# A change to a kernel

A Trainium2 kernel in Tile for eight cores. Each change is traced through the code before it is run; then its result is given, and at the end why.

## The inputs

From the reference program:

~~~python
D_MODEL = 1024
BATCH = 1
SEQ = 1024
DEPTH = 1
GLA_HEADS = 4
GLA_DK = 64
GLA_DV = 128
GLA_KEY = GLA_HEADS * GLA_DK
GLA_VAL = GLA_HEADS * GLA_DV
GLA_RANK = 16
GLA_TAU = 16.0
GLA_CHUNK = 64
SGU_HEADS = 4
SGU_CHUNK = 128
SGU_W = 512
SGU_DH = SGU_W // SGU_HEADS
CONV_GROUPS = 4
CONV_W = 512
CONV_K = 3
N_BRANCH = 3
D_FF = 2816
FFN_CONV_K = 3
EPS = 1e-6
IN_SPLITS = (GLA_KEY, GLA_KEY, GLA_VAL, GLA_VAL, GLA_RANK, SGU_W, SGU_W, CONV_W, CONV_W, CONV_W, N_BRANCH * D_MODEL)
IN_COLS = 2 * GLA_KEY + 2 * GLA_VAL + GLA_RANK + 2 * SGU_W + 3 * CONV_W + N_BRANCH * D_MODEL
kernel_name = 'hybrid_gla_sgu_shortconv_convffn'
_first_inputs = setup_float32
_narrow_inputs = setup_float32
~~~

The reference program's inputs, by name, type and shape, before any split over the cores:

~~~text
x: bfloat16 [1, 1024, 1024]
norm_mix: bfloat16 [1, 1024]
w_in: bfloat16 [1, 1024, 7184]
gla_w_alpha: bfloat16 [1, 16, 256]
gla_b_alpha: bfloat16 [1, 256]
gla_norm: bfloat16 [1, 512]
gla_w_out: bfloat16 [1, 512, 1024]
sgu_ln_g: bfloat16 [1, 512]
sgu_ln_b: bfloat16 [1, 512]
sgu_ws: bfloat16 [1, 4, 128, 128]
sgu_bs: bfloat16 [1, 4, 128]
sgu_w_out: bfloat16 [1, 512, 1024]
conv_w: bfloat16 [1, 3, 512]
conv_w_out: bfloat16 [1, 512, 1024]
w_o: bfloat16 [1, 1024, 1024]
norm_ffn: bfloat16 [1, 1024]
ffn_w_up: bfloat16 [1, 1024, 5632]
ffn_conv_w: bfloat16 [1, 3, 5632]
ffn_conv_b: bfloat16 [1, 5632]
ffn_w_down: bfloat16 [1, 2816, 1024]
norm_final: bfloat16 [1024]
~~~

## The kernel

This version passes the check below. Lines that stand in the diff are not repeated here, as marked.

~~~python
import numpy as np
import concourse.bass as bass
from concourse import mybir
from concourse.masks import make_identity
BF = mybir.dt.bfloat16
F32 = mybir.dt.float32
AF = mybir.ActivationFunctionType
ALU = mybir.AluOpType
AX = mybir.AxisListType
# ... lines 10 to 18 stand in the diff
    h = ("core_b", "hbm")
    return {
        "gla_w_alpha": (None, None, h),
        "gla_b_alpha": (None, h),
        "gla_norm": (None, h),
        "sgu_ln_g": (None, h),
        "sgu_ln_b": (None, h),
        "sgu_ws": (None, h, None, None),
        "sgu_bs": (None, h, None),
        "conv_w": (None, None, h),
    }
def kernel(tc, ins, outs):
    nc = tc.nc
    V, S, P, T, G = nc.vector, nc.scalar, nc.gpsimd, nc.tensor, nc.sync
# ... lines 33 to 41 stand in the diff
    with tc.sbuf_pool(name="sb", bufs=1) as sb, \
# ... lines 43 to 57 stand in the diff
        def big(name):
            return pa.tile([128, 512], F32, name=name, tag="A")
        def sml(shape, dt, name):
            return pb.tile(shape, dt, name=name, tag="B")
# ... lines 62 to 83 stand in the diff
        G.dma_start(out=wvs[:, :, 128:256], in_=w_in[:, :, bass.ds(hd * 128 + 2064, 128)])
# ... lines 85 to 136 stand in the diff
        for gv in range(2):
            for j in range(3):
                r0 = 8 + (gv * 3 + j) * 4
                w = FT[j]
                G.dma_start(out=pm2[r0:r0 + 3, 0:w],
                            in_=ins["ffn_conv_w"][0][:, bass.ds(pid * FC + DFF * gv + 128 * j, w)])
                G.dma_start(out=pm2[r0 + 3:r0 + 4, 0:w],
                            in_=ins["ffn_conv_b"][:, bass.ds(pid * FC + DFF * gv + 128 * j, w)])
# ... lines 145 to 217 stand in the diff
            stt = st([128, 2, 4], F32, "stt")
            gjunk = st([128, 128], BF, "gjunk")
            for i in range(4):
# ... lines 221 to 261 stand in the diff
            q_s = st([64, 8, 64], BF, "q_s")
            k_e = st([64, 8, 64], BF, "k_e")
            q_m = st([64, 8, 64], BF, "q_m")
            fl = lambda t: t[:].rearrange("p a b -> p (a b)")
            V.tensor_tensor(fl(k_s), k_b[:], enb[:], ALU.mult)
# ... lines 267 to 305 stand in the diff
                    T.matmul(phh[:, q, :], w[:, k, :], hTh[:, k, :], start=(q == 0 and k == 0), stop=(q == 1 and k == 7))
            chh = st([128, 2], F32, "chh")
            V.tensor_scalar(chh[:], phh[:, 0, :], hfm[:, 0:1], None, ALU.mult)
            pcv = st([128, 514], BF, "pcv")
            V.tensor_tensor(pcv[:, 0:2], phh[:, 1, :], chh[:], ALU.mult)
            pcc = proj("pcc", wcc)
            cc_b = st([128, 512], BF, "cc_b")
            S.activation(cc_b[:], pcc[:], AF.Copy)
            pcx = proj("pcx", wcx)
            V.tensor_tensor(pcv[:, 2:514], pcx[:], cc_b[:], ALU.mult)
            t1 = st([128, 512], BF, "t1")
            t2 = st([128, 512], BF, "t2")
            t3 = st([128, 512], BF, "t3")
# ... lines 319 to 353 stand in the diff
            T.matmul(pmx[:].rearrange("p (a b) -> p a b", a=4), ones[0:1, :],
# ... lines 355 to 389 stand in the diff
            xTo = st([128, 8, 128], BF, "xTo")
            S.activation(xTo[:], pxo[:], AF.Copy)
            pmp2 = sml([128, 32], BF, "pmp2")
# ... lines 393 to 436 stand in the diff
            x_a = [st([128, 3, 512], BF, f"x_a{h}") for h in range(2)]
            V.memset(x_a[0][96:128, 2, :], 0.0)
            V.memset(x_a[1][96:128, 2, :], 0.0)
            cw = [st([128, 512], BF, f"cw{t}") for t in range(6)]
            for h in range(2):
                rh = r_h[h][:].rearrange("p r (k t) -> p k r t", k=8)
                for j in range(3):
                    n = FT[j]
                    res = []
                    for gv in range(2):
                        t = gv * 3 + j
                        r0 = 8 + t * 4
                        p = big(f"pu{h}{t}")
                        for k in range(8):
                            T.matmul(p[0:n, :].rearrange("p (r t) -> p r t", r=8), wup[:, k, FC * gv + 128 * j:FC * gv + 128 * j + n],
                                     rh[:, k], start=(k == 0), stop=(k == 7))
                        S.activation(ub[t][0:n, 2 + 512 * h:514 + 512 * h], p[0:n, :], AF.Copy)
                        c = cw[t]
                        S.activation(c[0:n, :], p[0:n, :], AF.Identity, bias=prf[0:n, r0 + 3:r0 + 4],
                                     scale=prf[0:n, r0 + 2:r0 + 3])
                        V.scalar_tensor_tensor(c[0:n, :], ub[t][0:n, 1 + 512 * h:513 + 512 * h], prf[0:n, r0 + 1:r0 + 2],
                                               c[0:n, :], ALU.mult, ALU.add)
                        V.scalar_tensor_tensor(c[0:n, :], ub[t][0:n, 512 * h:512 + 512 * h], prf[0:n, r0:r0 + 1],
                                               c[0:n, :], ALU.mult, ALU.add)
# ... lines 461 to 466 stand in the diff
                pe = big(f"pe{h}")
                for k in range(4):
                    for q in range(2):
                        T.matmul(pe[64 * q:64 * q + 64, 128 * k:128 * k + 128], x2[h][:, 4 * q + k, :], ident[:],
                                 start=(k == 0), stop=False)
                for r in range(8):
                    for j in range(3):
                        n = FT[j]
                        for q in range(2):
# ... lines 476 to 489 stand in the diff
                    G.dma_start(out=out[512 * h:512 * h + 512, 512 * q:512 * q + 512].rearrange("(r t) f -> t r f", t=64),
                                in_=r_o[h][64 * q:64 * q + 64, :, :])
~~~

## The check

Each version is built for the chip and then run in the instruction-level simulator with its race detector on. The run must end, and the outputs must be finite and agree with the reference within bounds. A version can fail by a data race, a semaphore race, a deadlock, NaN or inf, wrong values, a read of memory that it has not written, or a refusal by the build. The simulator fills memory that was never written with NaN and refuses most reads of bytes that still belong to an earlier tile. Tile gives a tile its slot at its first write; tiles of one tag take their slots in the order in which the code first writes them, while other ready work may be reordered; a deadlock over slots is found when the kernel is built.

## Change 1, to the kernel above

~~~diff
--- before.py
+++ after.py
@@ -10,9 +10,11 @@
 GROUPS = [list(range(8))]
 EPS = 1e-6
 DFF = 2816
-EARLY = set("""xt xh xhn junk wvs wqk wsu wcc wcx wcb wg wgt hT v_t gv_t a_t gjunk aT q_b k_b sp cs eb enb
-k_s q_s k_e q_m kT sta s_b scm u_b cc_b pcv t1 t2 t3 th sg vn osq ost x_b0 x_b1 x_b2 x_g""".split())
-LATE = set("wdn ub x_a cw mg sq h2 fj fo".split())
+XS = set("xt xg gbc junk".split())
+EARLY = set("""xh wgt2 wgt1 wgt0 wvs wqk wsu wcc wcx wcb wg hT v_t gv_t a_t gjunk aT q_b k_b
+k_s q_s k_e q_m kT scm u_b cc_b pcv t1 t2 t3 th sg vn x_b0 x_b1 x_b2""".split())
+MID = set("x_g0 x_g1 x_g2 sta cs sp eb enb osq sgr".split())
+LATE = set("wdn ub x_a cw mg sq h2 xn fj fo".split())
 FC = 352
 FT = (128, 128, 96)
 def input_shard_spec():
@@ -33,9 +35,6 @@
     x = ins["x"][0]
     w_in = ins["w_in"][0].rearrange("(k p) c -> p k c", p=128)
     out = outs[0][0]
-    pid = G.partition_id()
-    hf = G.snap(pid // 4)
-    hd = G.snap(pid % 4)
     vpid = V.partition_id()
     vhf4 = V.snap((vpid // 4) * 4)
     vhd = V.snap(vpid % 4)
@@ -43,15 +42,19 @@
             tc.sbuf_pool(name="dy", bufs=1) as dy, \
             tc.psum_pool(name="pa", bufs=5) as pa, \
             tc.psum_pool(name="pb", bufs=3) as pb:
-        pos_e, pos_l = [0], [0]
+        pos_x, pos_e, pos_m, pos_l = [0], [20480], [0], [0]
         def at(cnt, shape, dt, name):
             n = int(np.prod(shape[1:])) * (2 if dt == BF else 4)
             t = dy.tile(shape, dt, name=name, offset=cnt[0])
             cnt[0] += (n + 31) // 32 * 32
             return t
         def st(shape, dt, name):
+            if name in XS:
+                return at(pos_x, shape, dt, name)
             if name in EARLY:
                 return at(pos_e, shape, dt, name)
+            if name in MID:
+                return at(pos_m, shape, dt, name)
             if name.rstrip("012345") in LATE:
                 return at(pos_l, shape, dt, name)
             return sb.tile(shape, dt, name=name)
@@ -62,22 +65,43 @@
         r_st = st([128, 8, 8], F32, "r_st")
         r_sm = st([64, 8, 128], F32, "r_sm")
         r_b = [st([128, 8, 64], BF, f"r_b{b}") for b in range(3)]
-        r_g = st([128, 8, 384], BF, "r_g")
+        r_g = [st([128, 8, 128], BF, f"r_g{b}") for b in range(3)]
         r_h = [st([128, 8, 512], BF, f"r_h{h}") for h in range(2)]
         r_a = [st([128, 8, 192], BF, f"r_a{h}") for h in range(2)]
         r_o = [st([128, 8, 512], BF, f"r_o{h}") for h in range(2)]
-        shared = [r_st, r_sm, *r_b, r_g, *r_h, *r_a, *r_o]
+        shared = [r_st, r_sm, *r_b, *r_g, *r_h, *r_a, *r_o]
+        scr = st([128, 4], F32, "scr")
+        V.memset(scr[:], 1.0)
+        idf = st([128, 128], F32, "idf")
+        make_identity(nc, idf[:])
+        ident = st([128, 128], BF, "ident")
+        V.tensor_copy(ident[:], idf[:])
+        ones = st([128, 128], BF, "ones")
+        V.memset(ones[:], 1.0)
+        S.activation(scr[:, 1:2], scr[:, 0:1], AF.Sqrt)
+        wout = [st([128, 4, 1024], BF, f"wo_{b}") for b in range(3)]
+        def wout_load(b, q):
+            nme = ("gla_w_out", "sgu_w_out", "conv_w_out")[b]
+            src = ins[nme][0].rearrange("(k p) c -> p k c", p=128)
+            G.dma_start(out=wout[b][:, 2 * q:2 * q + 2, :], in_=src[:, 2 * q:2 * q + 2, :])
+        gbc = st([128, 1024], BF, "gbc")
+        G.dma_start(out=gbc[:], in_=ins["norm_mix"][0].partition_broadcast(128))
+        pid = G.partition_id()
+        hf = G.snap(pid // 4)
+        hd = G.snap(pid % 4)
         xt = st([128, 4, 1024], BF, "xt")
         for i in range(4):
             G.dma_start(out=xt[:, i, :], in_=x[bass.ds(hf * 512 + 128 * i, 128), :])
         xh = st([2, 1024], BF, "xh")
-        S.dma_start(out=xh[:], in_=x[510:512, :])
-        pm1 = st([32, 128], BF, "pm1")
-        V.memset(pm1[:], 0.0)
-        S.dma_start(out=pm1[0:8, :], in_=ins["norm_mix"][0].rearrange("(k p) -> k p", p=128))
-        S.dma_start(out=pm1[8:9, :], in_=ins["gla_norm"][:, :])
-        S.dma_start(out=pm1[9:10, 0:64], in_=ins["gla_b_alpha"][:, :])
-        S.dma_start(out=pm1[10:13, :], in_=ins["conv_w"][0])
+        P.dma_start(out=xh[:], in_=x[510:512, :])
+        wgt = [st([128, 8, 256], BF, f"wgt{b}") for b in range(3)]
+        def wgt_load(b):
+            G.dma_start(out=wgt[b][:], in_=w_in[:, :, bass.ds(hd * 256 + 4112 + 1024 * b, 256)])
+        def wload(name, off):
+            t = st([128, 8, 128], BF, name)
+            G.dma_start(out=t[:], in_=w_in[:, :, bass.ds(hd * 128 + off, 128)])
+            return t
+        wgt_load(2)
         wvs = st([128, 8, 272], BF, "wvs")
         wqk = st([128, 8, 128], BF, "wqk")
         G.dma_start(out=wvs[:, :, 0:128], in_=w_in[:, :, bass.ds(hd * 128 + 512, 128)])
@@ -85,52 +109,41 @@
         G.dma_start(out=wvs[:, :, 256:272], in_=w_in[:, :, 1536:1552])
         G.dma_start(out=wqk[:, :, 0:64], in_=w_in[:, :, bass.ds(hd * 64, 64)])
         G.dma_start(out=wqk[:, :, 64:128], in_=w_in[:, :, bass.ds(hd * 64 + 256, 64)])
-        def wload(name, off):
-            t = st([128, 8, 128], BF, name)
-            G.dma_start(out=t[:], in_=w_in[:, :, bass.ds(hd * 128 + off, 128)])
-            return t
         wsu = wload("wsu", 1552)
+        pm1 = st([32, 128], BF, "pm1")
+        V.memset(pm1[:], 0.0)
+        P.dma_start(out=pm1[8:9, :], in_=ins["gla_norm"][:, :])
+        P.dma_start(out=pm1[9:10, 0:64], in_=ins["gla_b_alpha"][:, :])
+        P.dma_start(out=pm1[10:13, :], in_=ins["conv_w"][0])
         wal = st([16, 64], BF, "wal")
-        S.dma_start(out=wal[:], in_=ins["gla_w_alpha"][0])
+        P.dma_start(out=wal[:], in_=ins["gla_w_alpha"][0])
         ws_t = st([128, 128], BF, "ws_t")
-        S.dma_start(out=ws_t[:], in_=ins["sgu_ws"][0, 0])
+        P.dma_start(out=ws_t[:], in_=ins["sgu_ws"][0, 0])
         bs_t = st([1, 128], BF, "bs_t")
-        S.dma_start(out=bs_t[:], in_=ins["sgu_bs"][0])
+        P.dma_start(out=bs_t[:], in_=ins["sgu_bs"][0])
         lng = st([128, 128], BF, "lng")
-        S.dma_start(out=lng[:], in_=ins["sgu_ln_g"][0].partition_broadcast(128))
+        P.dma_start(out=lng[:], in_=ins["sgu_ln_g"][0].partition_broadcast(128))
         lnb = st([128, 128], BF, "lnb")
-        S.dma_start(out=lnb[:], in_=ins["sgu_ln_b"][0].partition_broadcast(128))
+        P.dma_start(out=lnb[:], in_=ins["sgu_ln_b"][0].partition_broadcast(128))
         wcc = wload("wcc", 3088)
         wcx = wload("wcx", 3600)
         wcb = wload("wcb", 2576)
         wg = wload("wg", 1024)
-        wgt = st([128, 8, 768], BF, "wgt")
-        for j in range(3):
-            G.dma_start(out=wgt[:, :, 256 * j:256 * j + 256],
-                        in_=w_in[:, :, bass.ds(hd * 768 + 4112 + 256 * j, 256)])
+        wgt_load(1)
+        wgt_load(0)
         hfm_d = nc.inline_tensor(np.repeat(np.array([0, 0, 0, 0, 1, 1, 1, 1], np.float32)[:, None], 128, 1), name="hfm_d")
         hfm = st([128, 1], F32, "hfm")
         G.dma_start(out=hfm[:], in_=hfm_d[bass.ds(pid, 1), :].rearrange("a p -> p a"))
         xo = st([128, 1024], BF, "xo")
         G.dma_start(out=xo[0:64, :], in_=x[bass.ds(pid * 64, 64), :])
         G.dma_start(out=xo[64:128, :], in_=x[bass.ds(pid * 64 + 512, 64), :])
-        wout = []
-        for b, nme in enumerate(("gla_w_out", "sgu_w_out", "conv_w_out")):
-            t = st([128, 4, 1024], BF, f"wo_{b}")
-            wout.append(t)
         for b in (2, 1, 0):
-            nme = ("gla_w_out", "sgu_w_out", "conv_w_out")[b]
-            src = ins[nme][0].rearrange("(k p) c -> p k c", p=128)
             for q in range(2):
-                G.dma_start(out=wout[b][:, 2 * q:2 * q + 2, :], in_=src[:, 2 * q:2 * q + 2, :])
+                wout_load(b, q)
         wo = st([128, 8, 1024], BF, "wo")
         src = ins["w_o"][0].rearrange("(k p) c -> p k c", p=128)
         for q in range(4):
             G.dma_start(out=wo[:, 2 * q:2 * q + 2, :], in_=src[:, 2 * q:2 * q + 2, :])
-        wup = st([128, 8, 704], BF, "wup")
-        src = ins["ffn_w_up"][0].rearrange("(k p) c -> p k c", p=128)
-        for gv in range(2):
-            G.dma_start(out=wup[:, :, FC * gv:FC * gv + FC], in_=src[:, :, bass.ds(pid * FC + DFF * gv, FC)])
         pm2 = st([32, 128], BF, "pm2")
         V.memset(pm2[:], 0.0)
         G.dma_start(out=pm2[0:8, :], in_=ins["norm_ffn"][0].rearrange("(k p) -> k p", p=128))
@@ -145,73 +158,97 @@
         gF = st([128, 512], BF, "gF")
         for q in range(2):
             G.dma_start(out=gF[64 * q:64 * q + 64, :], in_=ins["norm_final"][512 * q:512 * q + 512].partition_broadcast(64))
-        idf = st([128, 128], F32, "idf")
-        make_identity(nc, idf[:])
-        ident = st([128, 128], BF, "ident")
-        V.tensor_copy(ident[:], idf[:])
-        ones = st([128, 128], BF, "ones")
-        V.memset(ones[:], 1.0)
+        wup = st([128, 8, 704], BF, "wup")
+        src = ins["ffn_w_up"][0].rearrange("(k p) c -> p k c", p=128)
+        for gv in range(2):
+            G.dma_start(out=wup[:, :, FC * gv:FC * gv + FC], in_=src[:, :, bass.ds(pid * FC + DFF * gv, FC)])
         pair = st([128, 128], F32, "pair")
-        V.tensor_copy(pair[:], idf[:])
-        V.tensor_copy(pair[0:64, 64:128], idf[0:64, 0:64])
-        V.tensor_copy(pair[64:128, 0:64], idf[64:128, 64:128])
+        P.tensor_copy(pair[:], idf[:])
+        P.tensor_copy(pair[0:64, 64:128], idf[0:64, 0:64])
+        P.tensor_copy(pair[64:128, 0:64], idf[64:128, 64:128])
         upper = st([128, 128], BF, "upper")
         P.affine_select(out=upper[:], in_=ones[:], pattern=[[1, 128]], compare_op=ALU.is_ge, fill=0.0,
                         base=0, channel_multiplier=-1)
         cmask = st([128, 128], BF, "cmask")
-        V.tensor_copy(cmask[:], upper[:])
-        V.memset(cmask[0:64, 64:128], 0.0)
+        P.tensor_copy(cmask[:], upper[:])
+        P.memset(cmask[0:64, 64:128], 0.0)
         rmask = st([64, 8, 64], BF, "rmask")
         V.memset(rmask[:], 1.0)
         V.memset(rmask[:, :, 0:1], 0.0)
         ones8 = st([64, 8], F32, "ones8")
         V.memset(ones8[:], 1.0)
-        pmp = sml([128, 32], BF, "pmp")
-        T.transpose(pmp[:], pm1[:], ident[0:32, 0:32])
-        prm = st([128, 32], F32, "prm")
-        V.tensor_copy(prm[:], pmp[:])
-        gnh = st([128, 1], F32, "gnh")
-        V.tensor_scalar(gnh[:], prm[:, 8:9], 0.5, None, ALU.mult)
-        nba = st([128, 1], F32, "nba")
-        V.tensor_scalar(nba[:], prm[:, 9:10], -1.0, None, ALU.mult)
-        with tc.collective(replica_groups=GROUPS, shared_outs=[t[:] for t in shared], sems=12) as cc:
+        mhalf = st([128, 4], F32, "mhalf")
+        V.memset(mhalf[:], -0.5)
+        with tc.collective(replica_groups=GROUPS, shared_outs=[t[:] for t in shared], sems=14) as cc, \
+                tc.manual_schedule(engines={mybir.EngineType.PE, mybir.EngineType.Activation, mybir.EngineType.SP}):
             sems = list(cc.sems)
             def xchg(dst, src_ap, **kw):
                 sem = sems.pop(0)
                 inc = cc.remote_dma_broadcast_einops(dst, src_ap, remote_sem=sem, **kw)
                 cc.wait_inc(sem, inc, acquire=[dst])
+            wrm = sml([128, 512], F32, "wrm")
+            for i in range(40):
+                T.matmul(wrm[:, 0:128], ident[:], ident[:], start=(i == 0), stop=(i == 39))
             ss = st([128, 4], F32, "ss")
             rs = st([128, 4], F32, "rs")
             junk = st([128, 1024], BF, "junk")
-            xn = xt
+            xg = st([128, 4, 1024], BF, "xg")
             hT = st([128, 8, 512], BF, "hT")
-            for g in range(2):
-                pts = [sml([128, 4, 256], BF, f"pt{g}{q}") for q in range(2)]
-                for i in (2 * g, 2 * g + 1):
+            dg = [st([128, 128], BF, f"dg{i}") for i in range(4)]
+            for i in range(4):
+                if i == 1:
+                    V.scalar_tensor_tensor(xg[:, i, :], xt[:, i, :], 1.0, xt[:, i, :], ALU.mult, ALU.mult,
+                                           accum_out=ss[:, i:i + 1])
+                else:
                     S.activation(junk[:], xt[:, i, :], AF.Square, accum_out=ss[:, i:i + 1])
-                    S.activation(rs[:, i:i + 1], ss[:, i:i + 1], AF.Sqrt, bias=EPS, scale=1.0 / 1024)
-                    V.reciprocal(rs[:, i:i + 1], rs[:, i:i + 1])
-                    V.tensor_scalar(xn[:, i, :], xt[:, i, :], rs[:, i:i + 1], None, ALU.mult)
-                    for k in range(8):
-                        T.transpose(pts[k // 4][:, k % 4, 128 * (i - 2 * g):128 * (i - 2 * g) + 128],
-                                    xn[:, i, 128 * k:128 * k + 128], ident[:])
-                for k in range(8):
-                    dst = hT[:, k, 256 * g:256 * g + 256]
-                    if k % 2:
-                        S.activation(dst, pts[k // 4][:, k % 4, :], AF.Copy, scale=prm[:, k:k + 1])
+                S.activation(rs[:, i:i + 1], ss[:, i:i + 1], AF.Sqrt, bias=EPS, scale=1.0 / 1024)
+                V.tensor_tensor(xg[:, i, :], xt[:, i, :], gbc[:], ALU.mult)
+                V.reciprocal(rs[:, i:i + 1], rs[:, i:i + 1])
+                V.tensor_scalar(dg[i][:], ident[:], rs[:, i:i + 1], None, ALU.mult)
+                for q in range(2):
+                    pt = big(f"pt{i}{q}")
+                    for k in range(4):
+                        T.matmul(pt[:, 128 * k:128 * k + 128], xg[:, i, 512 * q + 128 * k:512 * q + 128 * k + 128], dg[i][:],
+                                 start=(k == 0), stop=(k == 3))
+                    dst = hT[:, 4 * q:4 * q + 4, 128 * i:128 * i + 128]
+                    if q:
+                        V.tensor_copy(dst, pt[:].rearrange("p (a b) -> p a b", a=4))
                     else:
-                        V.tensor_scalar(dst, pts[k // 4][:, k % 4, :], prm[:, k:k + 1], None, ALU.mult)
+                        S.activation(dst, pt[:].rearrange("p (a b) -> p a b", a=4), AF.Copy)
             hs = st([2, 1], F32, "hs")
             S.activation(junk[0:2, :], xh[:], AF.Square, accum_out=hs[:])
             S.activation(hs[:], hs[:], AF.Sqrt, bias=EPS, scale=1.0 / 1024)
+            S.activation(scr[:, 2:3], scr[:, 0:1], AF.Gelu_apprx_tanh)
             V.reciprocal(hs[:], hs[:])
-            xhn = st([2, 1024], BF, "xhn")
-            V.tensor_scalar(xhn[:], xh[:], hs[:], None, ALU.mult)
-            ph = sml([128, 8, 2], BF, "ph")
+            V.tensor_tensor(xh[:], xh[:], gbc[0:2, :], ALU.mult)
+            dgh = st([2, 2], BF, "dgh")
+            V.tensor_scalar(dgh[:], ident[0:2, 0:2], hs[:], None, ALU.mult)
+            def proj(name, w, lo=0):
+                p = big(name)
+                for k in range(8):
+                    T.matmul(p[:], w[:, k, lo:lo + 128], hT[:, k, :], start=(k == 0), stop=(k == 7))
+                return p
+            x_g = [None] * 3
+            def gates(b):
+                x_g[b] = st([128, 8, 2, 64], BF, f"x_g{b}")
+                for j in range(2):
+                    p = proj(f"pg{b}{j}", wgt[b], 128 * j)
+                    S.activation(x_g[b][:, :, j, :], p[:].rearrange("p (s t) -> p s t", s=8), AF.Tanh, scale=0.5)
+                xchg(r_g[b][:], x_g[b][:].rearrange("p s j t -> p s (j t)"), rearrange="R p S f -> S p R f")
+            gates(2)
+            pmp = sml([128, 32], BF, "pmp")
+            T.transpose(pmp[:], pm1[:], ident[0:32, 0:32])
+            prm = st([128, 32], F32, "prm")
+            V.tensor_copy(prm[:], pmp[:])
+            gnh = st([128, 1], F32, "gnh")
+            V.tensor_scalar(gnh[:], prm[:, 8:9], 0.5, None, ALU.mult)
+            nba = st([128, 1], F32, "nba")
+            V.tensor_scalar(nba[:], prm[:, 9:10], -1.0, None, ALU.mult)
+            ph = sml([128, 8, 2], F32, "ph")
             for k in range(8):
-                T.transpose(ph[:, k, :], xhn[:, 128 * k:128 * k + 128], ident[0:2, 0:2])
+                T.matmul(ph[:, k, :], xh[:, 128 * k:128 * k + 128], dgh[:], start=(k == 0), stop=(k == 7))
             hTh = st([128, 8, 2], BF, "hTh")
-            V.tensor_tensor(hTh[:], ph[:], prm[:, 0:8].unsqueeze(2).to_broadcast([128, 8, 2]), ALU.mult)
+            V.tensor_copy(hTh[:], ph[:])
             v_t = st([128, 4, 128], BF, "v_t")
             gv_t = st([128, 4, 128], BF, "gv_t")
             a_t = st([128, 4, 16], BF, "a_t")
@@ -221,41 +258,43 @@
                 p = big(f"pv{i}")
                 for k in range(8):
                     T.matmul(p[:, 0:272], hT[:, k, 128 * i:128 * i + 128], wvs[:, k, :], start=(k == 0), stop=(k == 7))
+                V.tensor_copy(a_t[:, i, :], p[:, 256:272])
                 V.tensor_copy(v_t[:, i, :], p[:, 0:128])
-                V.tensor_copy(a_t[:, i, :], p[:, 256:272])
                 S.activation(gv_t[:, i, :], p[:, 128:256], AF.Gelu_apprx_tanh, accum_out=stt[:, 0, i:i + 1])
                 V.scalar_tensor_tensor(gjunk[:], gv_t[:, i, :], 1.0, gv_t[:, i, :], ALU.mult, ALU.mult,
                                        accum_out=stt[:, 1, i:i + 1])
             xchg(r_st[:], stt[:].rearrange("p a b -> p (a b)"), repeat="R p f -> S p R f")
-            pa_t = sml([16, 512], BF, "pa_t")
-            for i in range(4):
-                T.transpose(pa_t[:, 128 * i:128 * i + 128], a_t[:, i, :], ident[:])
-            aT = st([16, 512], BF, "aT")
-            V.tensor_copy(aT[:], pa_t[:])
-            pz = sml([64, 512], F32, "pz")
-            T.matmul(pz[:], wal[:], aT[:], start=True, stop=True)
-            pqk = big("pqk")
-            for k in range(8):
-                T.matmul(pqk[:], wqk[:, k, :], hT[:, k, :], start=(k == 0), stop=(k == 7))
+            pqk = proj("pqk", wqk)
             q_b = st([64, 512], BF, "q_b")
             k_b = st([64, 512], BF, "k_b")
             S.activation(q_b[:], pqk[0:64, :], AF.Copy, scale=0.125)
             V.tensor_copy(k_b[:], pqk[64:128, :])
+            pa_t = sml([16, 512], BF, "pa_t")
+            for i in range(4):
+                T.transpose(pa_t[:, 128 * i:128 * i + 128], a_t[:, i, :], ident[:])
+            aT = st([16, 512], BF, "aT")
+            V.tensor_copy(aT[:], pa_t[:])
+            psu = proj("psu", wsu)
+            pz = sml([64, 512], F32, "pz")
+            T.matmul(pz[:], wal[:], aT[:], start=True, stop=True)
+            u_b = st([128, 512], BF, "u_b")
+            S.activation(u_b[:], psu[:], AF.Gelu_apprx_tanh)
             sp = st([64, 512], F32, "sp")
             S.activation(sp[:], pz[:], AF.Softplus, bias=nba[0:64, :], scale=-1.0)
+            S.activation(scr[:, 3:4], scr[:, 0:1], AF.Exp)
             cs = st([64, 8, 64], F32, "cs")
             V.tensor_tensor_scan(cs[:].rearrange("p a b -> p (a b)"), rmask[:].rearrange("p a b -> p (a b)"),
                                  sp[:], 0.0, ALU.mult, ALU.add)
+            pcu = st([64, 9], F32, "pcu")
+            V.memset(pcu[:, 0:1], 0.0)
+            V.tensor_tensor_scan(pcu[:, 1:9], ones8[:], cs[:, :, 63], 0.0, ALU.mult, ALU.add)
             eb = st([64, 512], BF, "eb")
             enb = st([64, 512], BF, "enb")
             csf = cs[:].rearrange("p a b -> p (a b)")
             S.activation(enb[:], csf, AF.Exp, scale=1.0 / 16)
-            S.activation(eb[:], csf, AF.Exp, scale=-1.0 / 16)
             dec = st([64, 8], F32, "dec")
             S.activation(dec[:], cs[:, :, 63], AF.Exp, scale=-1.0 / 16)
-            pcu = st([64, 9], F32, "pcu")
-            V.memset(pcu[:, 0:1], 0.0)
-            V.tensor_tensor_scan(pcu[:, 1:9], ones8[:], cs[:, :, 63], 0.0, ALU.mult, ALU.add)
+            S.activation(eb[:], csf, AF.Exp, scale=-1.0 / 16)
             pex = st([64, 8], F32, "pex")
             S.activation(pex[:], pcu[:, 0:8], AF.Exp, scale=-1.0 / 16)
             k_s = st([64, 8, 64], BF, "k_s")
@@ -267,39 +306,6 @@
             V.tensor_tensor(k_e[:], k_s[:], dec[:].unsqueeze(2).to_broadcast([64, 8, 64]), ALU.mult)
             V.tensor_tensor(fl(q_s), q_b[:], eb[:], ALU.mult)
             V.tensor_tensor(q_m[:], q_s[:], pex[:].unsqueeze(2).to_broadcast([64, 8, 64]), ALU.mult)
-            pke = sml([128, 4, 64], BF, "pke")
-            for i in range(4):
-                T.transpose(pke[:, i, :], k_e[:, 2 * i:2 * i + 2, :].rearrange("p a b -> p (a b)"), ident[0:64, 0:64])
-            kT = st([128, 4, 64], BF, "kT")
-            V.tensor_copy(kT[:], pke[:])
-            pst = [sml([64, 4, 128], F32, f"pst{p}") for p in range(2)]
-            for i in range(4):
-                for p in range(2):
-                    T.matmul(pst[p][:, i, :], kT[64 * p:64 * p + 64, i, :], v_t[64 * p:64 * p + 64, i, :],
-                             start=(i == 0), stop=(i == 3))
-            sta = st([64, 9, 128], F32, "sta")
-            V.memset(sta[:, 0, :], 0.0)
-            for n in range(8):
-                V.scalar_tensor_tensor(sta[:, n + 1, :], sta[:, n, :], dec[:, n:n + 1], pst[n % 2][:, n // 2, :],
-                                       ALU.mult, ALU.add)
-            xchg(r_sm[:], sta[:, 8, :], repeat="R p f -> S p R f")
-            s_b = st([64, 8, 128], BF, "s_b")
-            P.tensor_copy(s_b[:], sta[:, 0:8, :])
-            psc = big("psc")
-            for i in range(4):
-                T.matmul(psc[:, 128 * i:128 * i + 128], k_s[:, 2 * i:2 * i + 2, :].rearrange("p a b -> p (a b)"),
-                         q_s[:, 2 * i:2 * i + 2, :].rearrange("p a b -> p (a b)"), start=(i == 0), stop=(i == 3))
-            scm = st([128, 4, 128], BF, "scm")
-            V.scalar_tensor_tensor(scm[:], psc[:].rearrange("p (a b) -> p a b", a=4), 3.0e38,
-                                   cmask[:].unsqueeze(1).to_broadcast([128, 4, 128]), ALU.min, ALU.mult)
-            def proj(name, w, lo=0):
-                p = big(name)
-                for k in range(8):
-                    T.matmul(p[:], w[:, k, lo:lo + 128], hT[:, k, :], start=(k == 0), stop=(k == 7))
-                return p
-            psu = proj("psu", wsu)
-            u_b = st([128, 512], BF, "u_b")
-            S.activation(u_b[:], psu[:], AF.Gelu_apprx_tanh)
             phh = sml([128, 2, 2], F32, "phh")
             for q, w in enumerate((wcc, wcx)):
                 for k in range(8):
@@ -319,35 +325,59 @@
             V.tensor_scalar(t1[:], pcv[:, 2:514], prm[:, 12:13], None, ALU.mult)
             V.scalar_tensor_tensor(t2[:], pcv[:, 1:513], prm[:, 11:12], t1[:], ALU.mult, ALU.add)
             V.scalar_tensor_tensor(t3[:], pcv[:, 0:512], prm[:, 10:11], t2[:], ALU.mult, ALU.add)
+            pke = sml([128, 4, 64], BF, "pke")
+            for i in range(4):
+                T.transpose(pke[:, i, :], k_e[:, 2 * i:2 * i + 2, :].rearrange("p a b -> p (a b)"), ident[0:64, 0:64])
+            kT = st([128, 4, 64], BF, "kT")
+            V.tensor_copy(kT[:], pke[:])
             pcb = proj("pcb", wcb)
+            pst = [sml([64, 4, 128], F32, f"pst{p}") for p in range(2)]
+            for i in range(4):
+                for p in range(2):
+                    T.matmul(pst[p][:, i, :], kT[64 * p:64 * p + 64, i, :], v_t[64 * p:64 * p + 64, i, :],
+                             start=(i == 0), stop=(i == 3))
+            sta = st([64, 9, 128], F32, "sta")
+            V.memset(sta[:, 0, :], 0.0)
+            for n in range(8):
+                V.scalar_tensor_tensor(sta[:, n + 1, :], sta[:, n, :], dec[:, n:n + 1], pst[n % 2][:, n // 2, :],
+                                       ALU.mult, ALU.add)
+            xchg(r_sm[:], sta[:, 8, :], repeat="R p f -> S p R f")
+            s_b = st([64, 8, 128], BF, "s_b")
+            P.tensor_copy(s_b[:], sta[:, 0:8, :])
+            psc = big("psc")
+            for i in range(4):
+                T.matmul(psc[:, 128 * i:128 * i + 128], k_s[:, 2 * i:2 * i + 2, :].rearrange("p a b -> p (a b)"),
+                         q_s[:, 2 * i:2 * i + 2, :].rearrange("p a b -> p (a b)"), start=(i == 0), stop=(i == 3))
+            scm = st([128, 4, 128], BF, "scm")
+            V.scalar_tensor_tensor(scm[:], psc[:].rearrange("p (a b) -> p a b", a=4), 3.0e38,
+                                   cmask[:].unsqueeze(1).to_broadcast([128, 4, 128]), ALU.min, ALU.mult)
             x_b = [st([128, 512], BF, f"x_b{b}") for b in range(3)]
             V.tensor_tensor(x_b[2][:], pcb[:], t3[:], ALU.mult)
             def a2a(b):
                 xchg(r_b[b][:], x_b[b][:].rearrange("p (s t) -> p s t", s=8), rearrange="R p S t -> S p R t")
             a2a(2)
-            pgo = proj("pgo", wg)
-            th = st([128, 512], BF, "th")
-            S.activation(th[:], pgo[:], AF.Tanh, scale=0.5)
-            sg = st([128, 512], BF, "sg")
-            V.scalar_tensor_tensor(sg[:], th[:], 1.0, pgo[:], ALU.add, ALU.mult)
-            pws = sml([128, 128], BF, "pws")
-            T.transpose(pws[:], ws_t[:], ident[:])
-            wsT = st([128, 128], BF, "wsT")
-            V.tensor_tensor(wsT[:], pws[:], upper[:], ALU.mult)
             lst = st([128, 8], F32, "lst")
             V.tensor_reduce(lst[:], r_st[:, bass.ds(vhf4, 4), :].rearrange("p r c -> p c r"), AX.X, ALU.add)
             V.tensor_scalar(lst[:], lst[:], 1.0 / 512, None, ALU.mult)
             lvr = st([128, 4], F32, "lvr")
             V.tensor_tensor(lvr[:], lst[:, 0:4], lst[:, 0:4], ALU.mult)
             V.tensor_tensor(lvr[:], lst[:, 4:8], lvr[:], ALU.subtract)
-            V.tensor_scalar(lvr[:], lvr[:], 0.0, None, ALU.max)
-            S.activation(lvr[:], lvr[:], AF.Sqrt, bias=EPS)
-            V.reciprocal(lvr[:], lvr[:])
+            V.tensor_scalar(lvr[:], lvr[:], 0.0, EPS, ALU.max, ALU.add)
+            P.tensor_tensor(lvr[:], lvr[:], mhalf[:], ALU.pow)
             vn = st([128, 4, 128], BF, "vn")
             for i in range(4):
                 V.tensor_scalar(vn[:, i, :], gv_t[:, i, :], lst[:, i:i + 1], lvr[:, i:i + 1], ALU.subtract, ALU.mult)
             V.tensor_tensor(vn[:], vn[:], lng[:].unsqueeze(1).to_broadcast([128, 4, 128]), ALU.mult)
             V.tensor_tensor(vn[:], vn[:], lnb[:].unsqueeze(1).to_broadcast([128, 4, 128]), ALU.add)
+            pws = sml([128, 128], BF, "pws")
+            T.transpose(pws[:], ws_t[:], ident[:])
+            wsT = st([128, 128], BF, "wsT")
+            V.tensor_tensor(wsT[:], pws[:], upper[:], ALU.mult)
+            pgo = proj("pgo", wg)
+            th = st([128, 512], BF, "th")
+            S.activation(th[:], pgo[:], AF.Tanh, scale=0.5)
+            sg = st([128, 512], BF, "sg")
+            V.scalar_tensor_tensor(sg[:], th[:], 1.0, pgo[:], ALU.add, ALU.mult)
             pmx = big("pmx")
             for i in range(4):
                 T.matmul(pmx[:, 128 * i:128 * i + 128], vn[:, i, :], wsT[:], start=(i == 0), stop=False)
@@ -355,35 +385,26 @@
                      bs_t[:].unsqueeze(1).to_broadcast([1, 4, 128]), start=False, stop=True)
             V.tensor_tensor(x_b[1][:], pmx[:], u_b[:], ALU.mult)
             a2a(1)
+            smb = st([64, 128], BF, "smb")
+            V.tensor_scalar(smb[:].unsqueeze(1), r_sm[:, bass.ds(vhd, 1), :], hfm[0:64, 0:1], None, ALU.mult)
             po = big("po")
             for i in range(4):
                 T.matmul(po[:, 128 * i:128 * i + 128], v_t[:, i, :], scm[:, i, :], start=(i == 0), stop=False)
             for n in range(1, 8):
                 T.matmul(po[:, 64 * n:64 * n + 64], s_b[:, n, :], q_s[:, n, :], start=False, stop=False)
-            smb = st([64, 128], BF, "smb")
-            V.tensor_scalar(smb[:].unsqueeze(1), r_sm[:, bass.ds(vhd, 1), :], hfm[0:64, 0:1], None, ALU.mult)
             T.matmul(po[:], smb[:], fl(q_m), start=False, stop=True)
             osq = st([128, 512], BF, "osq")
             S.activation(osq[:], po[:], AF.Square)
-            pos = big("pos")
-            T.matmul(pos[:], ones[:], osq[:], start=True, stop=True)
-            ost = st([128, 512], F32, "ost")
-            S.activation(ost[:], pos[:], AF.Sqrt, bias=EPS, scale=1.0 / 128)
-            V.reciprocal(ost[:], ost[:])
-            V.tensor_tensor(ost[:], sg[:], ost[:], ALU.mult)
-            V.scalar_tensor_tensor(x_b[0][:], po[:], gnh[:, 0:1], ost[:], ALU.mult, ALU.mult)
-            a2a(0)
-            x_g = dy.tile([128, 8, 6, 64], BF, name="x_g", offset=0)
-            for j in range(6):
-                p = proj(f"pg{j}", wgt, 128 * j)
-                S.activation(x_g[:, :, j, :], p[:].rearrange("p (s t) -> p s t", s=8), AF.Tanh, scale=0.5)
-            xchg(r_g[:], x_g[:].rearrange("p s j t -> p s (j t)"), rearrange="R p S f -> S p R f")
-            wdn = [st([128, 8, 1024], BF, f"wdn{j}") for j in range(3)]
-            src = ins["ffn_w_down"][0].rearrange("(r q) n -> q r n", q=FC)
-            for j in range(3):
-                for q in range(4):
-                    G.dma_start(out=wdn[j][0:FT[j], 2 * q:2 * q + 2, :],
-                                in_=src[128 * j:128 * j + FT[j], 2 * q:2 * q + 2, :])
+            gates(1)
+            pos = sml([128, 4], F32, "pos")
+            for i in range(4):
+                T.matmul(pos[:, i:i + 1], osq[:, 128 * i:128 * i + 128], ones[:, 0:1], start=(i == 0), stop=(i == 3))
+            ov = st([128, 4], F32, "ov")
+            V.tensor_scalar(ov[:], pos[:], 1.0 / 128, EPS, ALU.mult, ALU.add)
+            P.tensor_tensor(ov[:], ov[:], mhalf[:], ALU.pow)
+            odg = st([128, 4, 128], BF, "odg")
+            for i in range(4):
+                V.tensor_scalar(odg[:, i, :], ident[:], ov[:, i:i + 1], None, ALU.mult)
             pxo = sml([128, 8, 128], BF, "pxo")
             for k in range(8):
                 T.transpose(pxo[:, k, :], xo[:, 128 * k:128 * k + 128], ident[:])
@@ -393,44 +414,75 @@
             T.transpose(pmp2[:], pm2[:], ident[0:32, 0:32])
             prf = st([128, 32], F32, "prf")
             V.tensor_copy(prf[:], pmp2[:])
-            x2 = []
-            for h in range(2):
-                py = [None] * 3
-                for b in (2, 1, 0):
-                    py[b] = big(f"py{h}{b}")
-                    for m in range(8):
-                        for d in range(4):
-                            T.matmul(py[b][:, 64 * m:64 * m + 64], wout[b][:, d, 128 * m:128 * m + 128],
-                                     r_b[b][:, 4 * h + d, :], start=(m == 0 and d == 0), stop=(m == 7 and d == 3))
-                mg = [st([128, 512], BF, f"mg{h}{b}") for b in range(3)]
-                gall = r_g[:].rearrange("p r f -> p (r f)")
-                for b in (2, 1, 0):
-                    o = (4 * h * 6 + 8 * b) * 64
-                    V.scalar_tensor_tensor(mg[b][:], gall[:, o:o + 512], 1.0, py[b][:], ALU.add, ALU.mult)
-                V.tensor_tensor(mg[2][:], mg[2][:], mg[1][:], ALU.add)
-                V.tensor_tensor(mg[0][:], mg[2][:], mg[0][:], ALU.add)
-                pc = big(f"pc{h}")
+            nfb = st([128, 8], BF, "nfb")
+            V.tensor_copy(nfb[:], pmp2[:, 0:8])
+            por = sml([128, 512], F32, "por")
+            for i in range(4):
+                T.matmul(por[:, 128 * i:128 * i + 128], ones[:], odg[:, i, :], start=(i == 0), stop=(i == 3))
+            sgr = st([128, 512], BF, "sgr")
+            V.tensor_tensor(sgr[:], sg[:], por[:], ALU.mult)
+            V.scalar_tensor_tensor(x_b[0][:], po[:], gnh[:, 0:1], sgr[:], ALU.mult, ALU.mult)
+            a2a(0)
+            gates(0)
+            S.activation(scr[:, 1:2], scr[:, 0:1], AF.Sqrt)
+            py = {}
+            mg = {}
+            x2, h2, xn = [], [], []
+            def yproj(h, b):
+                p = big(f"py{h}{b}")
+                for m in range(8):
+                    for d in range(4):
+                        T.matmul(p[:, 64 * m:64 * m + 64], wout[b][:, d, 128 * m:128 * m + 128],
+                                 r_b[b][:, 4 * h + d, :], start=(m == 0 and d == 0), stop=(m == 7 and d == 3))
+                t = st([128, 512], BF, f"mg{h}{b}")
+                V.scalar_tensor_tensor(t[:], r_g[b][:, 4 * h:4 * h + 4, :].rearrange("p r f -> p (r f)"), 1.0, p[:],
+                                       ALU.add, ALU.mult)
+                mg[h, b] = t
+            def w_o(h):
+                V.tensor_tensor(mg[h, 0][:], mg[h, 2][:], mg[h, 0][:], ALU.add)
+                pc = sml([128, 512], F32, f"pc{h}")
                 for m in range(8):
                     for k in range(8):
                         T.matmul(pc[:, 64 * m:64 * m + 64], wo[:, k, 128 * m:128 * m + 128],
-                                 mg[0][:, 64 * k:64 * k + 64], start=(m == 0 and k == 0), stop=(m == 7 and k == 7))
+                                 mg[h, 0][:, 64 * k:64 * k + 64], start=(m == 0 and k == 0), stop=(m == 7 and k == 7))
                 xx = st([128, 8, 64], BF, f"x2{h}")
                 V.scalar_tensor_tensor(xx[:], pc[:].rearrange("p (a b) -> p a b", a=8), 0.5,
                                        xTo[:, :, 64 * h:64 * h + 64], ALU.mult, ALU.add)
                 x2.append(xx)
                 sq = st([128, 8, 64], BF, f"sq{h}")
                 S.activation(sq[:], xx[:], AF.Square)
+                xnn = st([128, 8, 64], BF, f"xn{h}")
+                V.tensor_tensor(xnn[:], xx[:], nfb[:].unsqueeze(2).to_broadcast([128, 8, 64]), ALU.mult)
+                return sq, xnn
+            def normx(h, sq, xnn):
                 pn = sml([128, 64], F32, f"pn{h}")
                 for k in range(8):
                     T.matmul(pn[:], ones[:], sq[:, k, :], start=(k == 0), stop=(k == 7))
                 sd = st([128, 64], F32, f"sd{h}")
                 S.activation(sd[:], pn[:], AF.Sqrt, bias=EPS, scale=1.0 / 1024)
-                h2 = st([128, 8, 64], BF, f"h2{h}")
                 V.reciprocal(sd[:], sd[:])
-                V.tensor_tensor(h2[:], xx[:], sd[:].unsqueeze(1).to_broadcast([128, 8, 64]), ALU.mult)
-                xchg(r_h[h][:], h2[:].rearrange("p a b -> p (a b)"), repeat="R p f -> S p R f")
-            for k in range(8):
-                V.tensor_scalar(wup[:, k, :], wup[:, k, :], prf[:, k:k + 1], None, ALU.mult)
+                t = st([128, 8, 64], BF, f"h2{h}")
+                V.tensor_tensor(t[:], xnn[:], sd[:].unsqueeze(1).to_broadcast([128, 8, 64]), ALU.mult)
+                xchg(r_h[h][:], t[:].rearrange("p a b -> p (a b)"), repeat="R p f -> S p R f")
+            yproj(0, 2)
+            yproj(0, 1)
+            V.tensor_tensor(mg[0, 2][:], mg[0, 2][:], mg[0, 1][:], ALU.add)
+            yproj(0, 0)
+            yproj(1, 2)
+            a = w_o(0)
+            yproj(1, 1)
+            V.tensor_tensor(mg[1, 2][:], mg[1, 2][:], mg[1, 1][:], ALU.add)
+            normx(0, *a)
+            yproj(1, 0)
+            a = w_o(1)
+            normx(1, *a)
+            S.activation(scr[:, 2:3], scr[:, 0:1], AF.Silu)
+            wdn = [st([128, 8, 1024], BF, f"wdn{j}") for j in range(3)]
+            src = ins["ffn_w_down"][0].rearrange("(r q) n -> q r n", q=FC)
+            for q in range(4):
+                for j in range(3):
+                    G.dma_start(out=wdn[j][0:FT[j], 2 * q:2 * q + 2, :],
+                                in_=src[128 * j:128 * j + FT[j], 2 * q:2 * q + 2, :])
             ub = [st([128, 2 + 1024], BF, f"ub{t}") for t in range(6)]
             for t in range(6):
                 V.memset(ub[t][:, 0:2], 0.0)
@@ -461,6 +513,8 @@
                         res.append(c)
                     S.activation(res[0][0:n, :], res[0][0:n, :], AF.Silu)
                     V.tensor_tensor(x_a[h][0:n, j, :], res[0][0:n, :], res[1][0:n, :], ALU.mult)
+                if h:
+                    S.activation(scr[:, 1:2], scr[:, 0:1], AF.Sqrt)
                 xchg(r_a[h][:].rearrange("p r (j t) -> p r j t", j=3),
                      x_a[h][:].rearrange("p j (s t) -> p j s t", s=8), rearrange="R p j S t -> S p R j t")
             for h in range(2):
@@ -476,14 +530,13 @@
                             T.matmul(pe[64 * q:64 * q + 64, :], r_a[h][0:n, r, 64 * j:64 * j + 64],
                                      wdn[j][0:n, r, 512 * q:512 * q + 512], start=False, stop=(r == 7 and j == 2))
                 fs = st([128, 1], F32, f"fs{h}")
-                fj = st([128, 512], BF, f"fj{h}")
-                S.activation(fj[:], pe[:], AF.Square, accum_out=fs[:])
+                fo = st([128, 512], BF, f"fo{h}")
+                S.activation(fo[:], pe[:], AF.Square, accum_out=fs[:])
                 pf = sml([128, 1], F32, f"pf{h}")
                 T.matmul(pf[:], pair[:], fs[:], start=True, stop=True)
                 fr = st([128, 1], F32, f"fr{h}")
                 S.activation(fr[:], pf[:], AF.Sqrt, bias=EPS, scale=1.0 / 1024)
                 V.reciprocal(fr[:], fr[:])
-                fo = st([128, 512], BF, f"fo{h}")
                 V.scalar_tensor_tensor(fo[:], pe[:], fr[:, 0:1], gF[:], ALU.mult, ALU.mult)
                 xchg(r_o[h][:], fo[:], repeat="R p f -> S p R f")
                 for q in range(2):
~~~

### Trace

1. Inventory, in diff order.
 - Name sets: new XS and MID, revised EARLY and LATE, with counters `pos_x, pos_e, pos_m, pos_l = [0], [20480], [0], [0]`.
 - `pid`, `hf` and `hd` move below the `gbc` load.
 - `r_g` becomes three [128, 8, 128] tiles. `scr`, `gbc` and three `wgt` tiles are new.
 - Small loads move from S to P. Masks move from V to P. `mhalf` is new.
 - `sems=14`, and `manual_schedule` covers PE, Activation and SP.
 - The norm and its transpose become matmuls against `dg`, as does the halo against `dgh`.
 - `gates(b)` is split out. QKV, SGU, conv and state are reordered. LN and GLA rsqrt use `ALU.pow` on P, with `odg`/`por`.
 - The merge becomes `yproj`/`w_o`/`normx`. `wup` scaling is replaced by `nfb`. `fj` goes, and `fo` serves as scratch.

2. Low `dy` bytes. XS: `gbc` 0–2048, `xt` 2048–10240, `junk` 10240–12288, `xg` 12288–20480, which meets the start of `pos_e` exactly. MID, in call order: `x_g2` 0–2048, `sp` to 4096, `cs` to 6144, `eb` to 7168, `enb` to 8192, `sta` to 12800, `osq` to 13824, `x_g1` to 15872, `sgr` to 16896, `x_g0` to 18944. MID stays below EARLY. Does `x_g2` overwrite `gbc` while it is needed? The last `gbc` read is `V.tensor_tensor(xh[:], xh[:], gbc[0:2, :], ALU.mult)`, traced before `gates(2)`. Tile tracks that release. The last `xt`, `xg` and `junk` uses also precede `sp`.

3. EARLY: `xh` 2048, `wgt` 12288, `wvs` 4352, six 2048-byte weights 12288, `hT` 8192, and the rest 23456, for 62624 bytes and an end at 83104. LATE: `mg` 6144, `sq` 2048, `xn` 2048, `wdn` 49152, `ub` 6 x 2080 = 12480, `x_a` 6144, `cw` 6144, `fo` 2048, total 86208. The old EARLY sum was 90784, so `dy` shrinks by 4576. In `sb`, `s_b` adds 2048, `dg` 1024, `odg` 1024, and `scr`, `mhalf`, `ov`, `nfb` and `dgh` about 160, together 4256. `r_g` is 6144 both ways. The net is about -320 bytes, so space does not grow.

4. Names under `rstrip("012345")`: "xn0" gives "xn" and "mg02" gives "mg", both in LATE. "h20" gives "h", so `h2` lands in `sb`, as it did before. No two names are placed at conflicting live bytes.

5. Does each exchange find a semaphore? `r_g` 3, `r_st` 1, `r_sm` 1, `r_b` 3, `r_h` 2, `r_a` 2, `r_o` 2 make 14 pops of 14. No semaphore is reused.

6. Main norm. `T.matmul(pt[:, 128*k...], xg[...], dg[i][:])` gives xg.T times diag(rs), which is the transposed, normalised block. For q=0, k=0 `start` clears the bank's bits. k=1..3 write other columns and overwrite there, as the Trainium skill's PSUM page states for clear bits. The fp32 [128, 512] tile is one bank. At i=1 V writes squares to `xg[:, 1, :]` and then overwrites them with x*g; the accumulator goes to `ss[:, 1]`, which `rs` reads on ACT across a tracked dependency. Rounding `rs` to bf16 costs about 0.2 to 0.4 percent, of the order of existing bf16 roundings. The gain enters through `gbc`, so the missing pm1 rows 0:8 matter only if `prm[:, 0:8]` is read. The only old readers were the removed hT copies and the old `hTh`. Rows 8–12 are still loaded after the memset.

7. Halo. `xh` is squared by ACT before V multiplies it in place, a tracked write-after-read. The [2,128].T @ [2,2] matmul gives [128,2], and `ph` is now F32, which suits a plain matmul. Eight disjoint column pairs share one first start.

8. Gate layout. Old flat blocks were 6*hd + j = 8b + m. New columns start at `hd * 256 + 4112 + 1024 * b`, so block m = 2*hd + j. `r_g[b][:, 4*h:4*h+4, :]` flattened is (r, j, t) = 64*m + t, matching the `py` columns 64*m. For h=1, r=7, j=1 gives m=7, the last. Correct.

9. PSUM slots with PE pinned to program order. Tag A has 5: `pt`, `pg`, `pv`, `pqk`, `psu` and the conv tiles are each consumed shortly after. `po` is held from its matmuls to `x_b[0]`, and in between only `pg10` and `pg11` are needed, so three are live. Tag B has 3: `pst0` and `pst1` come after `pke` is copied by `kT`. `pos` is released by `ov`, `pxo` by `xTo`, `pmp2` by `prf` and `nfb`, and only then is `por` due. `pc` is followed by `pn`. At most two or three are live, and each release is traced before the claim that needs it. `wrm` is never read and frees after its last matmul.

10. Can pinned ACT or SP order form a cycle? ACT's `rs` at i=1 needs V's accumulation, traced earlier. `scr` column 0 is written by a memset and columns 1 to 3 are only outputs. On SP the `wdn` loads wait for `x_g0`, `wgt` and `hT` to be finished with, all traced earlier; after them come only the output stores among the printed SP work. On every core the send of each `xchg` is traced before its first consumer. The trace is itself a valid order.

11. GLA output. `pos[:, i]` = osq block .T @ ones column, a sum over dv per token. `ov` is (sum/128 + EPS)^-0.5, `odg` a diagonal, and `ones.T @ odg` broadcasts it per token column, replacing the old reciprocal of `ost`. `sgr` has one PSUM input (`por`), and the `x_b[0]` product also has one (`po`). The values agree.

12. `P.tensor_tensor(..., ALU.pow)` reads and writes only SBUF: `lvr`, `ov`, `mhalf`. GpSimd may not touch PSUM and does not here. `max(0)+EPS` keeps the base positive. Whether the builder accepts pow on this engine the Trainium skill does not say; this stays a residual risk. The mask and `pair` copies on P stay within each partition, so each Q7 core reads only its own output.

13. Merge. `mg[0,2] += mg[0,1]` precedes `w_o(0)`, which adds `mg[0,0]`, and the same holds for h=1. `xnn` = x2 * norm_ffn in block order k, so dropping the `wup` scaling is balanced. `x2` stays raw for `pe`. `sq0` at 4096 and `xn0` at 5120 cover old `cs` bytes, long dead. `mg02` at 0 covers `x_g2`, whose send must finish first, tracked through the exchange's read.

14. Tail. ACT writes `fo` as scratch, then V overwrites it after `fr`, which depends on that activation's accumulator. The order is closed.

15. No fault emerged. The riskiest new access is the overlay of `x_g2` and `sta` on XS bytes, closed by the `xh`/`gbc` multiply and the `xg` matmuls preceding them in the trace. The remaining doubts are pow on P and the unseen scheduler and collective helpers. The forecast is a pass.

Verdict before the run: it passes the check (chance of passing: 77 in 100).

### Result

The version passed the check.

## Why change 1 passed

A near version deadlocked:

~~~text
concourse.bass_interp.DeadlockException: Deadlock detected!
Tile sta_602 (needed by I-603, InstMemset from kernel.py::337) is waiting for a slot of tag 'offset=8192 bytes=4608 bufs=1 align_bytes=32' of pool 'dy' (bufs=1); live tiles on the bytes of that tag's free slots: wgt0_148.
Tile ub0_1178 (needed by I-1184, InstMemset from kernel.py::485) is waiting for a slot of tag 'offset=59392 bytes=2080 bufs=1 align_bytes=32' of pool 'dy' (bufs=1); live tiles on the bytes of that tag's free slots: hT_289.
[cut]
~~~

From that version to this one:

~~~diff
--- before.py
+++ after.py
@@ -11,5 +11,6 @@
 EPS = 1e-6
 DFF = 2816
-EARLY = set("""xt xg gbc junk xh wgt2 wgt1 wgt0 wvs wqk wsu wcc wcx wcb wg hT v_t gv_t a_t gjunk aT q_b k_b
+XS = set("xt xg gbc junk".split())
+EARLY = set("""xh wgt2 wgt1 wgt0 wvs wqk wsu wcc wcx wcb wg hT v_t gv_t a_t gjunk aT q_b k_b
 k_s q_s k_e q_m kT scm u_b cc_b pcv t1 t2 t3 th sg vn x_b0 x_b1 x_b2""".split())
 MID = set("x_g0 x_g1 x_g2 sta cs sp eb enb osq sgr".split())
@@ -42,5 +43,5 @@
             tc.psum_pool(name="pa", bufs=5) as pa, \
             tc.psum_pool(name="pb", bufs=3) as pb:
-        pos_e, pos_m, pos_l = [0], [0], [0]
+        pos_x, pos_e, pos_m, pos_l = [0], [20480], [0], [0]
         def at(cnt, shape, dt, name):
             n = int(np.prod(shape[1:])) * (2 if dt == BF else 4)
@@ -49,4 +50,6 @@
             return t
         def st(shape, dt, name):
+            if name in XS:
+                return at(pos_x, shape, dt, name)
             if name in EARLY:
                 return at(pos_e, shape, dt, name)
~~~

The version could most easily have broken where `sta` takes its slot. MID is laid from byte 0: `x_g2`, `sp`, `cs`, `eb` and `enb` fill 8192 bytes, so `sta` holds 8192–12800. Here those bytes belonged only to `xt`, `junk` and `xg`, whose last uses are traced before `V.memset(sta[:, 0, :], 0.0)`. `pos_x, pos_e, pos_m, pos_l = [0], [20480], [0], [0]` starts `xh` at 20480 and `wgt0` at 22528, above MID's end at 18944.

In the near version `gbc` (2048), `xt` (8192) and `xh` (2048) came first in the one EARLY counter, so `wgt0` sat at 12288–16384 and shared 512 bytes with `sta`. The message names that pair: `sta_602` waits at offset 8192, live tile `wgt0_148`. `wgt0` is last read by `gates(0)`, traced later; on the pinned PE queue that follows the `po` matmuls, which read `s_b`, a copy of `sta`. That closes the cycle.

`ub0` at 59392 waiting for `hT` is likely a consequence, since `gates(0)` also reads `hT`. In the passing layout `hT` (51456–59648) still meets `ub0`, but `gates(0)` can finish. The deciding rule, from the message and the code: a slot is granted only when earlier tiles on its bytes are released.

The trace in hindsight. The forecast was right. Step 2 decided it: MID ends at 18944, "MID stays below EARLY". Recounted, its offsets hold, as do step 3's 62624, 83104, 86208 and 90784. Step 15 names the `sta` overlay, though the XS lines and the 20480 start protect it as much as the cited uses.

Step 12 is false at "each Q7 core reads only its own output". The `pair` copies read `idf`, and `P.tensor_copy(pair[64:128, 0:64], ...)` starts at partition 64, so cores 0–3 rewrite bytes that cores 4–7 wrote in `P.tensor_copy(pair[:], idf[:])`. Whether a wait separates them is not printed; on a chip, not run.

The pass settles that the builder accepts pow on P. Steps 10 and 15 lean on unseen scheduler and collective helpers.

To carry over. When tiles are overlaid by hand-set offsets and an engine's order is pinned, add up the offsets and check that no tile written earlier on a new tile's bytes has a last use that must itself wait for that new tile's first write, even for an overlap of a few hundred bytes.
